# Three attention mixers and their feed-forward layers over 256 tokens

A Trainium2 kernel in Tile, and a series of changes to it. Each change is traced through the code, then its result is given.

The kernel runs 256 tokens of width 1024 through `mixer1`, `ffn1`, `moba`, `ffn2(0)`, `mla` and `ffn2(1)`, and keeps the activations feature-major in eight `[P, T]` tiles. Weight units pass through the rotating tags "raw", "whi" and "wlo", and `unit` prepares up to three units ahead of the one in use. Operands are split into a high and a low F32R part, and three matmuls per product accumulate in PSUM. Each attention head writes its scores and an additive mask, multiplied by `self.identr`, into one PSUM tile (two, `S` and `W`, in `nsa`), which VectorE and ScalarE turn into probabilities. PE instructions keep the order of the code, Tile orders the other engines and makes all semaphores, and each stage opens its own PSUM pool of eight slots.

## The inputs

The reference program's inputs, by name, type and shape:

~~~text
x: float32 [1, 256, 1024]
norm1_g: float32 [1024]
w_in: float32 [1024, 7344]
rnn_conv_w: float32 [4, 1344]
rnn_conv_b: float32 [1344]
rg_w_a: float32 [16, 84, 84]
rg_b_a: float32 [1344]
rg_w_x: float32 [16, 84, 84]
rg_b_x: float32 [1344]
lru_lambda: float32 [1344]
w_rnn_out: float32 [1344, 1024]
q_norm_g: float32 [64]
k_cmp_norm_g: float32 [64]
k_slc_norm_g: float32 [64]
k_win_norm_g: float32 [64]
cmp_pe_k: float32 [32, 64]
cmp_w1_k: float32 [2048, 128]
cmp_w2_k: float32 [128, 64]
cmp_pe_v: float32 [32, 64]
cmp_w1_v: float32 [2048, 128]
cmp_w2_v: float32 [128, 64]
w_attn_out: float32 [1024, 1024]
w_out: float32 [1024, 1024]
norm2_g: float32 [1024]
w_up: float32 [1024, 6144]
ffn_conv_w: float32 [3, 6144]
ffn_conv_b: float32 [6144]
w_down: float32 [3072, 1024]
norm_mix_2: float32 [2, 1024]
norm_ffn_2: float32 [2, 1024]
norm_final_2: float32 [1024]
a_w_qkv_2: float32 [1, 1024, 3072]
a_w_o_2: float32 [1, 1024, 1024]
b_w_in_2: float32 [1, 1024, 672]
b_q_norm_2: float32 [1, 384]
b_w_uq_2: float32 [1, 384, 1536]
b_kv_norm_2: float32 [1, 256]
b_w_ukv_2: float32 [1, 256, 2048]
b_w_o_2: float32 [1, 1024, 1024]
c_w_qkv_2: float32 [0, 1024, 9216]
c_w_o_2: float32 [0, 1024, 1024]
d_w_qkv_2: float32 [0, 1024, 3072]
d_w_o_2: float32 [0, 1024, 1024]
ffn_w_gate_2: float32 [2, 1024, 2816]
ffn_conv_w_2: float32 [2, 3, 2816]
ffn_conv_b_2: float32 [2, 2816]
ffn_w_up_2: float32 [2, 1024, 2816]
ffn_w_down_2: float32 [2, 2816, 1024]
~~~

## The kernel

This version passes the check below. Parts that the changes do not touch are left out, as marked.

~~~python
from contextlib import ExitStack
import numpy as np
import concourse.bass as bass
import concourse.tile as tile
from concourse import mybir
F32 = mybir.dt.float32
F32R = mybir.dt.float32r
AF = mybir.ActivationFunctionType
ALU = mybir.AluOpType
AX = mybir.AxisListType
P = 128
T = 256
D = 1024
NX = D // P
HD = 64
NH = 16
DR = 1344
NR = 11
RB = 84
DF1 = 3072
DF2 = 2816
NF1 = DF1 // P
NF2 = DF2 // P
EPS = 1e-6
WU = 1024
NEG = -1e30
QL, KL, RP = 384, 256, 32
W_RX, W_RG, W_Q = 0, DR, 2 * DR
W_KC = W_Q + D
W_VC, W_KS, W_VS, W_KW, W_VW = (W_KC + 256 * i for i in range(1, 6))
W_G = W_VW + 256
W_MR = W_G + 3 * NH
W_MA = W_MR + D
PAR = [
# ... lines 35 to 41 left out
PO = {}
# ... lines 43 to 46 left out
NPAR = _o
CST = [
# ... lines 49 to 51 left out
CO = {}
# ... lines 53 to 56 left out
NCST = _o
def _cols(v):
    v = np.asarray(v, np.float32).reshape(-1)
    n = -(-v.size // P)
    out = np.zeros(n * P, np.float32)
    out[: v.size] = v
    return out.reshape(n, P).T
def _dup(v):
    v = np.asarray(v, np.float32)
    return np.concatenate([v, v])[:, None]
# ... lines 67 to 94 left out
def _band_used(m):
    lo, hi = m * P, min((m + 1) * P, DR)
    k0, k1 = lo // RB * RB, -(-hi // RB) * RB
    return [k for k in (m - 1, m, m + 1) if 0 <= k < NR and k * P < k1 and (k + 1) * P > k0]
# ... lines 99 to 128 left out
class Net:
    def __init__(self, tc, I, out, dbg=None):
        self.tc, self.nc, self.I, self.out = tc, tc.nc, I, out
        self.dbg = dbg or (lambda *a: None)
        self.n = 0
    def t(self, pool, shape, tag, dt=F32, bufs=None):
        self.n += 1
        kw = {} if bufs is None else {"bufs": bufs}
        return pool.tile(list(shape), dt, tag=tag, name=f"{tag}_{self.n}", **kw)
    def ps(self, shape, tag="mm"):
        self.n += 1
        return self.psum.tile(list(shape), F32, tag=tag, bufs=self.psb[tag], name=f"{tag}_{self.n}")
    def mm(self, out, l, r, start, stop):
        self.nc.tensor.matmul(out, l, r, start=start, stop=stop, skip_group_check=True)
    def par(self, name, i=0, n=1):
        o = PO[name] + i
        return self.part[:, o : o + n]
    def c(self, name):
        o, n = CO[name]
        return self.cst[:, o : o + n]
    def plan(self, specs):
        self.specs += specs
    @staticmethod
    def _view(t, shape):
        v = t[:, : int(np.prod(shape))]
        if len(shape) == 2:
            v = v.rearrange("p (a b) -> p a b", b=shape[1])
        elif len(shape) == 3:
            v = v.rearrange("p (a b c) -> p a b c", b=shape[1], c=shape[2])
        return v
    def _prep(self):
        key, shape, loads, parts, oshape = self.specs[self.si]
        self.si += 1
        nc = self.nc
        raw = self.t(self.wp, [P, WU], "raw", bufs=self.wb[0])
        hi = self.t(self.wp, [P, WU], "whi", F32R, bufs=self.wb[1])
        lo = self.t(self.wp, [P, WU], "wlo", F32R, bufs=self.wb[2])
        rv = self._view(raw, shape)
        for dst, src in loads:
# ... lines 168 to 179 left out
    def unit(self, key):
        while self.si < len(self.specs) and len(self.ready) < 1 + self.ahead:
            self._prep()
        k, h, l = self.ready.pop(0)
        assert k == key, (k, key)
        return h, l
    @staticmethod
    def spec(key, src, k0, nk, c0, ncol, parts=None, oshape=None, step=None):
        out = []
        step = step or max(1, WU // (oshape or ncol))
        for c in range(0, nk, step):
            n = min(step, nk - c)
            s = src[(k0 + c) * P : (k0 + c + n) * P, c0 : c0 + ncol].rearrange("(k p) c -> p k c", p=P)
            out.append((f"{key}.{c}", (n, ncol), [(lambda v: v, s)], parts, oshape and (n, oshape)))
        return out
# ... lines 195 to 204 left out
    def chunks(self, key, nk):
        c = 0
        while c < nk:
            h, l = self.unit(f"{key}.{c}")
            yield c, h, l
            c += h.shape[1]
# ... lines 211 to 219 left out
    def tm_tiles(self, p, key, xs, n=None):
        nk = len(xs)
        for c, h, l in self.chunks(key, nk):
            m = h.shape[1]
            for t in range(2):
                s = slice(t * P, (t + 1) * P)
                self.tm(p[:, t, :n], [(a[:, s], b[:, s]) for a, b in xs[c : c + m]], [h[:, k, :] for k in range(m)],
                        [l[:, k, :] for k in range(m)], first=(c == 0 and t == 0), last=(c + m == nk))
    def fm(self, out, lh, ll, xs, first=True, last=True):
        n = len(lh)
        for i in range(n):
            xh, xl = xs[i]
            self.mm(out, lh[i], xh, first and i == 0, False)
            self.mm(out, lh[i], xl, False, False)
            self.mm(out, ll[i], xh, False, last and i == n - 1)
    def tm(self, out, xs, rh, rl, first=True, last=True):
        n = len(xs)
        for i in range(n):
            xh, xl = xs[i]
            self.mm(out, xh, rh[i], first and i == 0, False)
            self.mm(out, xh, rl[i], False, False)
            self.mm(out, xl, rh[i], False, last and i == n - 1)
    def split(self, hi, lo, src, scale=None):
        nc = self.nc
        if scale is None:
            nc.scalar.activation(hi, src, AF.Copy)
            nc.vector.tensor_sub(lo, src, hi.bitcast(F32))
        else:
            nc.scalar.activation(hi, src, AF.Identity, scale=scale)
            nc.vector.scalar_tensor_tensor(lo, src, scale, hi.bitcast(F32), op0=ALU.mult, op1=ALU.subtract)
# ... lines 250 to 266 left out
    def xs(self):
        return list(zip(self.xh, self.xl))
    def rstd_of(self, msum, n, cols, scale=1.0):
        nc = self.nc
        m = self.t(self.sp, [P, cols], f"ms{cols}", bufs=2)
        nc.vector.tensor_scalar(m, msum, scale / n, EPS, op0=ALU.mult, op1=ALU.add)
        r = self.t(self.sp, [P, cols], f"rs{cols}", bufs=2)
        nc.gpsimd.tensor_tensor(r, m, self.mhalf[:, 0:1].to_broadcast([P, cols]), op=ALU.pow)
        return r
    def norm_stats(self):
        p = self.ps([P, 2])
        for j in range(2):
            self.mm(p[:, j : j + 1], self.acc[:, j * P : (j + 1) * P], self.c("ones"), True, True)
        self.rt = self.rstd_of(p, D, 2)
    def bcast(self, out, cols):
        for j, a in enumerate(cols):
            self.mm(out[:, j * P : (j + 1) * P], a, self.c("ident"), True, True)
    def norm_bcast(self):
        p = self.ps([P, T])
        self.bcast(p, [self.rt[:, j : j + 1].to_broadcast([P, P]) for j in range(2)])
        self.rb = self.t(self.sp, [P, T], "rb", bufs=2)
        self.nc.vector.tensor_copy(self.rb, p)
    def rb2(self, n=2):
        return self.rb[:, None, :].to_broadcast([P, n, T])
    def run_units(self, jobs, norm=True):
        pend = []
        for i, (prod, evac) in enumerate(jobs):
            r = prod()
            if norm and i < 2:
                pend.append((evac, r))
                if i == 0:
                    self.norm_stats()
                else:
                    self.norm_bcast()
                    for e, a in pend:
                        e(a)
            else:
                evac(r)
    def pair(self, key, tiles=(P, P)):
        def prod():
            p = self.ps([P, 2, T])
            self.fm_tiles([p[:w, j, :] for j, w in enumerate(tiles)], key, self.xs())
            return p
        return prod
    def build(self):
        tc, nc, I = self.tc, self.nc, self.I
        self.specs, self.si, self.ready, self.ahead = [], 0, [], 3
        self.wb = (5, 4, 4)
        with ExitStack() as ctx:
            cp = ctx.enter_context(tc.tile_pool(name="cp", bufs=1))
            self.wp = ctx.enter_context(tc.tile_pool(name="wp", bufs=1))
            self.xp = ctx.enter_context(tc.tile_pool(name="xp", bufs=1))
            self.sp = ctx.enter_context(tc.tile_pool(name="sp", bufs=1))
            ctx.enter_context(tc.manual_schedule(engines={mybir.EngineType.PE}))
            self.plan_all()
            self.cst = self.t(cp, [P, NCST], "cst")
            self.part = self.t(cp, [P, NPAR], "par")
            xin = []
            for h in range(2):
                xi = self.t(self.wp, [P, WU], "raw", bufs=self.wb[0]).rearrange("p (a b) -> p a b", a=2)
                nc.sync.dma_start(xi, I["x"][:, h * 512 : (h + 1) * 512].rearrange("(j p) c -> p j c", p=P))
                xin.append(xi)
            nc.scalar.dma_start(self.cst, I["cst"])
            nc.scalar.dma_start(self.part, I["par"])
            self.mhalf = self.t(cp, [P, 1], "mhalf")
            nc.vector.memset(self.mhalf, -0.5)
            self.zero = self.t(cp, [P, 256], "zero")
            nc.vector.memset(self.zero, 0.0)
            self.identr = self.t(cp, [P, P], "identr", F32R)
            nc.scalar.activation(self.identr, self.c("ident"), AF.Copy)
            mk = self.t(self.wp, [P, WU], "raw", bufs=self.wb[0])[:, :544]
            nc.scalar.dma_start(mk, I["msk"])
            self.maskr = self.t(cp, [P, 544], "maskr", F32R)
            nc.scalar.activation(self.maskr, mk, AF.Copy)
            self.m0r, self.m1r, self.m2r = self.maskr[:, :144], self.maskr[:, 144:288], self.maskr[:, 288:544]
            self.psb = {"mm": 3, "S": 2, "pT": 2, "o": 1}
            with tc.tile_pool(name="ps1", bufs=1, space=bass.MemoryType.PSUM) as self.psum:
                self.x = []
                for i in range(NX):
                    p = self.ps([P, T], "mm")
                    for j in range(2):
                        nc.tensor.transpose(p[:, j * P : (j + 1) * P], xin[i // 4][:, j, i % 4 * P : (i % 4 + 1) * P], self.c("ident"))
                    x = self.t(self.xp, [P, T], f"x{i}")
                    nc.vector.tensor_copy(x, p)
                    self.x.append(x)
                    self.norm_feed(i, x, "n1")
                self.mixer1()
            with tc.tile_pool(name="ps2", bufs=1, space=bass.MemoryType.PSUM) as self.psum:
                self.psb = {"mm": 8}
                self.ffn1()
            with tc.tile_pool(name="ps3", bufs=1, space=bass.MemoryType.PSUM) as self.psum:
                self.psb = {"mm": 3, "S": 2, "pT": 2, "o": 1}
                self.moba()
            with tc.tile_pool(name="ps4", bufs=1, space=bass.MemoryType.PSUM) as self.psum:
                self.psb = {"mm": 8}
                self.ffn2(0)
            with tc.tile_pool(name="ps5", bufs=1, space=bass.MemoryType.PSUM) as self.psum:
                self.psb = {"mm": 3, "S": 2, "pT": 2, "o": 1}
                self.mla()
            with tc.tile_pool(name="ps6", bufs=1, space=bass.MemoryType.PSUM) as self.psum:
                self.psb = {"mm": 8}
                self.ffn2(1)
        assert self.si == len(self.specs) and not self.ready
# ... lines 370 to 373 left out
        def cols(name, src, c0, n, nk=NX, w=256):
            for j in range(-(-n // w)):
                p(S(f"{name}{j}", src, 0, nk, c0 + w * j, min(w, n - w * j)))
# ... lines 377 to 452 left out
    def plan_ffn2(self, l):
        I, S = self.I, self.spec
        wg, wu, wd = I["ffn_w_gate"][l], I["ffn_w_up"][l], I["ffn_w_down"][l]
        for j in range(11):
            self.plan(S(f"f{l}g{j}", wg, 0, 8, 256 * j, 256) + S(f"f{l}u{j}", wu, 0, 8, 256 * j, 256))
        for j in range(4):
            self.plan(S(f"f{l}d{j}", wd, 0, NF2, 256 * j, 256))
    def mixer1(self):
        self.stage = "x1"
        tc, nc, I = self.tc, self.nc, self.I
        with tc.tile_pool(name="m1", bufs=1) as mp:
# ... lines 464 to 474 left out
            with tc.tile_pool(name="rn", bufs=1) as rp, tc.tile_pool(name="cm", bufs=1) as kp:
# ... lines 476 to 485 left out
            with tc.tile_pool(name="at", bufs=1) as ap:
# ... lines 487 to 554 left out
    def rg_evac(self, j):
        nc = self.nc
        def f(p):
            if j == 0:
                self.G = self.t(self.rp, [P, NR, T], "rn", bufs=5)
                nc.gpsimd.memset(self.G[64:, 10, :], 0.0)
            n, pp = (2, P) if j < 5 else (1, 64)
            nc.vector.tensor_mul(self.G[:pp, 2 * j : 2 * j + n, :], p[:pp, :n], self.rb2(n)[:pp])
        return f
    def rnn_scan(self):
# ... lines 565 to 567 left out
        A = self.t(rp, [P, NR, T], "rn", bufs=5)
# ... lines 569 to 572 left out
        H = self.t(rp, [P, NR, T], "rn", bufs=5)
# ... lines 574 to 599 left out
    def compress(self, kp):
        nc = self.nc
        hid = {}
        for n, pe, w in (("kc", "pek", "w1k"), ("vc", "pev", "w1v")):
            kk = self.kcf[n]
            X = self.t(kp, [P, 16, 4, 15], "tk", bufs=5)
# ... lines 606 to 611 left out
            XH = self.t(kp, [P, 16, 60], "tk", F32R, bufs=5)
            XL = self.t(kp, [P, 16, 60], "tk", F32R, bufs=5)
# ... lines 614 to 641 left out
        for a in range(2):
# ... lines 643 to 645 left out
            self.split(self.vcmp[0][r, :, c], self.vcmp[1][r, :, c], src)
        self.mm(p[:60, 1, 0:1], sq[0:64, :], self.c("ones")[0:64], True, True)
        m = self.t(kp, [60, 1], "cm_m")
        nc.vector.tensor_scalar(m, p[:60, 1, 0:1], 1.0 / HD, EPS, op0=ALU.mult, op1=ALU.add)
# ... lines 650 to 652 left out
    def compress_tail(self, kp):
        nc = self.nc
        r, ks = self.cmp_tail
        p = self.ps([P, 2, T])
        self.mm(p[:, 1, :60], r[:, 0:1].to_broadcast([60, P]), self.c("ident")[:60, :60], True, True)
        kn = self.t(kp, [P, 60], "ckn")
        nc.vector.tensor_mul(kn, p[:, 1, :60], ks)
# ... lines 660 to 668 left out
        def evac(i, n):
            def f(p):
                sq = self.t(kp, [P, 2, T], "ksq", bufs=2)
                nc.scalar.activation(sq, p, AF.Square)
                kr = self.t(kp, [P, 2, T], "kraw", bufs=2)
                nc.scalar.activation(kr, p, AF.Identity, scale=self.gains[:, i + 1 : i + 2])
                tmp[n] = (sq, kr)
            return f
        self.run_units([(self.pair(n + "0"), evac(i, n)) for i, n in enumerate(("ks", "kw"))], norm=False)
        self.kfin = tmp
    def keys_fin(self, kp):
# ... lines 680 to 683 left out
        for b, n in enumerate(("ks", "kw")):
            sq = self.kfin[n][0]
            for q in range(2):
                for t in range(2):
                    self.mm(s[:, t, b, q, :], sq[:, q, t * P : (t + 1) * P], self.c("bones"), True, True)
        sv = self.scale_tok(kp, p[:, 0, :16].rearrange("p (t c) -> p t c", t=2), 8, HD, 1.0, "k")
        return sv.rearrange("p t c -> p (t c)")
# ... lines 691 to 720 left out
        def tok(key, n):
            def prod():
                p = self.ps([P, 2, T])
                self.tm_tiles(p, key, self.xs(), n)
                return p
            return prod
        def evac(dst):
            def f(p):
                for t in range(2):
                    v = self.t(kp, [P, 4, 1, HD], "vf", bufs=2)
                    nc.scalar.activation(v.rearrange("p g a d -> p (g a d)"), p[:, t, :], AF.Identity, scale=self.rt[:, t : t + 1])
                    o = [x[:, t].rearrange("p g (u d) -> p g u d", u=2) for x in dst]
                    self.split(o[0], o[1], v.to_broadcast([P, 4, 2, HD]))
            return f
        def gates(p):
            h = self.t(kp, [P, 2], "hrt")
            nc.vector.tensor_scalar(h, self.rt, 0.5, None, op0=ALU.mult)
            for t in range(2):
                o = self.gate[:, :, :, 1 - t]
                src = p[:, t, :48].rearrange("p (h b) -> p h b", b=3)
                nc.scalar.activation(o, src, AF.Tanh, scale=h[:, t : t + 1])
            nc.vector.tensor_scalar(self.gate, self.gate, 0.5, 0.5, op0=ALU.mult, op1=ALU.add)
# ... lines 743 to 751 left out
    def queries(self, ap):
        nc = self.nc
        Q = self.Q = {}
        def proj(j):
            p = self.ps([P, 2, T])
            self.fm_tiles([p[:, 0, :], p[:, 1, :]], f"q{j // 2}{j % 2}", self.xs())
            sq = self.t(ap, [P, 2, T], "ksq", bufs=2)
            nc.scalar.activation(sq, p, AF.Square)
            hl = [self.t(ap, [P, 2, T], f"q{i}", F32R, bufs=2) for i in range(2)]
            self.split(hl[0], hl[1], p)
            Q[j] = hl + [sq]
        def scale(j):
            sq = Q[j].pop()
            p = self.ps([P, 2, 2, 2])
            for t in range(2):
                for r in range(2):
                    self.mm(p[:, t, r, :], sq[:, r, t * P : (t + 1) * P], self.c("bones"), True, True)
            r = self.scale_tok(ap, p.rearrange("p t r u -> p t (r u)"), 4, HD, HD ** -0.5, "q")
            s = self.t(ap, [P, 4, 2], "sqt", bufs=2)
# ... lines 771 to 774 left out
    def rnn_out(self):
# ... lines 776 to 788 left out
        self.dbg("yr", self.yr)
    def mm_scores(self, out, q, k, first=True):
        for i, ((qh, ql), (kh, kl)) in enumerate(zip(q, k)):
            self.mm(out, qh, kh, first and i == 0, False)
            self.mm(out, qh, kl, False, False)
            self.mm(out, ql, kh, False, False)
    def pT_split(self, pool, pt, dst, i, n):
        self.split(dst[0][:n, i, :], dst[1][:n, i, :], pt)
    def nsa(self, ap):
# ... lines 798 to 826 left out
            f = lambda t: t.rearrange("p a b -> p (a b)")
            if w == "mr":
                nc.scalar.activation(m, m, AF.Tanh, scale=0.5)
                nc.vector.scalar_tensor_tensor(f(self.yr[:, s]), f(m), 1.0, f(self.yr[:, s]), op0=ALU.add, op1=ALU.mult)
            else:
                nc.scalar.activation(self.mga[:, s], m, AF.Tanh, scale=0.5)
            yield
        def fill_units():
            qproj(1)
            yield
            qscale(1)
            yield from mg_unit("mr", None, 0)
            yield from mg_unit("mr", None, 1)
            qproj(2)
            yield
            qscale(2)
            yield from mg_unit("mr", None, 2)
            yield from mg_unit("mr", None, 3)
            qproj(3)
            yield
            qscale(3)
            for j in range(4):
                yield from mg_unit("ma", self.mga, j)
        fill = fill_units()
        def head(hh):
            ab, ur = divmod(hh, 4)
            (a, b), (u, r) = divmod(ab, 2), divmod(ur, 2)
            return ab, a, b, u, r
        def scores(hh):
            ab, a, b, u, r = head(hh)
            g = 2 * a + u
            rows = slice(64 * u, 64 * u + 64)
            qh, ql = (self.Q[ab][i][rows, r, :] for i in range(2))
            q0, q1 = [(qh[:, :P], ql[:, :P])], [(qh[:, P:], ql[:, P:])]
            kh, kl = (self.kslc[i][rows, a, :] for i in range(2))
            S = self.ps([P, 512], "S")
            self.mm_scores(S[:, 0:272], q1, [(kh, kl)])
            self.mm(S[:, 128:272], self.identr, self.m1r, False, True)
            self.mm_scores(S[:, 272:416], q0, [(kh[:, :144], kl[:, :144])], False)
            self.mm(S[:, 272:416], self.identr, self.m0r, False, True)
            kh, kl = (self.kwin[i][rows, a, :] for i in range(2))
            W = self.ps([P, 512], "S")
            self.mm_scores(W[:, 0:256], q1, [(kh, kl)])
            self.mm_scores(W[:, 256:384], q0, [(kh[:, :P], kl[:, :P])], False)
            self.mm(W[:, 128:384], self.identr, self.m2r, False, True)
            nm = self.t(ap, [P, 3, 2], "nm", bufs=3)
            mx = lambda o, x, axis=AX.X: nc.vector.reduce_max(o, x, axis=axis, negate=True)
            s1 = lambda t: t[:, 0:288].rearrange("p (a b) -> p a b", b=144)[:, :, :P]
            cm = S[:, 128:416]
            cmv = bass.AP(tensor=cm.tensor, offset=cm.offset, ap=[list(cm.ap[0]), [272, 2], [1, 16]])
            mx(nm[:, 0, 0:1], s1(S), AX.XY)
            mx(nm[:, 0, 1:2], S[:, 272:400])
            mx(nm[:, 1, 0:1], W[:, 0:256])
            mx(nm[:, 1, 1:2], W[:, 256:384])
            mx(nm[:, 2, :], cmv)
            nc.vector.tensor_scalar(nm[:, 2, :], nm[:, 2, :], 1e20, None, op0=ALU.min)
            sq = self.Q[ab][2][:, 2 * r + u, :]
            nb = self.t(ap, [P, 3, 2], "nb", bufs=3)
            nc.vector.tensor_mul(nb, nm, sq[:, None, :].to_broadcast([P, 3, 2]))
            sums = self.t(ap, [P, 3, 2], "sums", bufs=3)
            Ps = self.t(ap, [P, 416], "Ps", bufs=2)
            Pw = self.t(ap, [P, 384], "Pw", bufs=2)
            def ex(o, i, b, t):
                nc.scalar.activation(o, i, AF.Exp, scale=sq[:, t : t + 1], bias=nb[:, b, t : t + 1], accum_out=sums[:, b, t : t + 1])
            ex(s1(Ps), s1(S), 0, 0)
            ex(Ps[:, 272:400], S[:, 272:400], 0, 1)
            ex(Ps[:, 128:144], S[:, 128:144], 2, 0)
            ex(Ps[:, 400:416], S[:, 400:416], 2, 1)
            ex(Pw[:, 0:256], W[:, 0:256], 1, 0)
            ex(Pw[:, 256:384], W[:, 256:384], 1, 1)
            rc = self.t(ap, [P, 3, 2], "rc", bufs=3)
            nc.vector.tensor_scalar(sums, sums, 1e-30, None, op0=ALU.max)
            nc.vector.reciprocal(rc, sums)
            h = 4 * g + 2 * b + r
            nc.vector.tensor_mul(rc[:, 0:2], rc[:, 0:2], self.gate[:, h, 1:3, :])
            nc.vector.tensor_mul(rc[:, 2], rc[:, 2], self.gate[:, h, 0, :])
            sca = lambda o, i, b, t: nc.vector.tensor_scalar(o, i, rc[:, b, t : t + 1], None, op0=ALU.mult)
            sca(s1(Ps), s1(Ps), 0, 0)
            sca(Ps[:, 272:400], Ps[:, 272:400], 0, 1)
            sca(Pw[:, 0:256], Pw[:, 0:256], 1, 0)
            sca(Pw[:, 256:384], Pw[:, 256:384], 1, 1)
            pcc = pc[(hh // 2) % 2]
# ... lines 909 to 934 left out
        def pv(j, pt):
# ... lines 936 to 938 left out
            O = self.ps([P, 2, T], "o")
            first = True
            for key, v in (("s", self.vslc), ("w", self.vwin)):
                th, tl = pt[key]
# ... lines 943 to 953 left out
            self.mm(O, vh, cl, False, False)
            self.mm(O, vl, ch, False, True)
            for u in range(2):
                rr = slice(64 * u, 64 * u + 64)
# ... lines 958 to 996 left out
    def out_proj(self, name, xs, gname):
        nc = self.nc
        for j in range(4):
            p = self.ps([P, 2, T])
            self.fm_tiles([p[:, 0, :], p[:, 1, :]], f"{name}{j}", xs)
            for i in range(2):
                self.residual(2 * j + i, p[:, i, :], gname)
    def residual(self, i, p, gname):
        self.nc.vector.tensor_add(self.x[i], self.x[i], p)
        self.dbg(f"{self.stage}.{i}", self.x[i])
        self.norm_feed(i, self.x[i], gname)
    def conv3(self, fp, u, tag, w, nt, i, b):
        nc = self.nc
        a = self.t(fp, [P, T], tag, bufs=4)
        nc.scalar.activation(a, u, AF.Identity, scale=self.par(w, 2 * nt + i), bias=self.par(b, i))
        for k in (1, 0):
            sh = 2 - k
            nc.vector.scalar_tensor_tensor(a[:, sh:], u[:, : T - sh], self.par(w, k * nt + i), a[:, sh:], op0=ALU.mult, op1=ALU.add)
        return a
    def down(self, name, hid, gname):
        self.out_proj(name, hid, gname)
    def ffn1(self):
        self.stage = "x2"
        tc, nc = self.tc, self.nc
        with tc.tile_pool(name="f1", bufs=1) as fp:
            hid = []
            gl = {}
            def evac_g(j):
                def f(p):
                    u = self.t(fp, [P, 2, T], "u", bufs=3)
                    nc.vector.tensor_mul(u, p, self.rb2())
                    for i in range(2):
                        a = self.conv3(fp, u[:, i, :], "cg", "fcw", 48, 2 * j + i, "fcb")
                        nc.scalar.activation(a, a, AF.Gelu_apprx_tanh)
                        gl[2 * j + i] = a
                return f
            def evac_v(j):
                def f(p):
                    u = self.t(fp, [P, 2, T], "u", bufs=3)
                    nc.vector.tensor_mul(u, p, self.rb2())
                    for i in range(2):
                        a = self.conv3(fp, u[:, i, :], "cv", "fcw", 48, 24 + 2 * j + i, "fcb")
                        m = 2 * j + i
                        nc.vector.tensor_mul(a, a, gl.pop(m))
                        hh, hl = self.t(fp, [P, T], f"hh{m}", F32R), self.t(fp, [P, T], f"hl{m}", F32R)
                        self.split(hh, hl, a)
                        hid.append((hh, hl))
                return f
            jobs = []
            for j in range(12):
                jobs += [(self.pair(f"ug{j}"), evac_g(j)), (self.pair(f"uv{j}"), evac_v(j))]
            self.run_units(jobs)
            self.down("dn", hid, "mix0")
    def ffn2(self, l):
        self.stage = "x4"
        tc, nc, I = self.tc, self.nc, self.I
        with tc.tile_pool(name=f"f2{l}", bufs=1) as fp:
            hid = []
            gl = {}
            if l == 1:
                gfin = self.t(fp, [P, D], "gfin")
                nc.gpsimd.dma_start(gfin, I["norm_final"].to_broadcast([P, D]))
                xtm = self.t(fp, [P, 2, D], "xtm")
            def evac_g(j):
                def f(p):
                    u = self.t(fp, [P, 2, T], "u", bufs=3)
                    nc.vector.tensor_mul(u, p, self.rb2())
                    g = self.t(fp, [P, 2, T], "gl", bufs=3)
                    for i in range(2):
                        a = self.conv3(fp, u[:, i, :], "cg", f"f2w{l}", NF2, 2 * j + i, f"f2b{l}")
                        nc.scalar.activation(g[:, i, :], a, AF.Gelu)
                    gl[j] = g
                return f
            def evac_u(j):
                def f(p):
                    g = gl.pop(j)
                    nc.vector.tensor_mul(g, g, self.rb2())
                    nc.vector.tensor_mul(g, g, p)
                    hh, hl = self.t(fp, [P, 2, T], f"hh{j}", F32R), self.t(fp, [P, 2, T], f"hl{j}", F32R)
                    self.split(hh, hl, g)
                    for i in range(2):
                        hid.append((hh[:, i, :], hl[:, i, :]))
                return f
            jobs = []
            for j in range(11):
                jobs += [(self.pair(f"f{l}g{j}"), evac_g(j)), (self.pair(f"f{l}u{j}"), evac_u(j))]
            self.run_units(jobs)
            if l == 0:
                self.down("f0d", hid, "mix1")
                return
            for i in range(NX):
                p = self.ps([P, 2, P])
                for t in range(2):
                    nc.tensor.transpose(p[:, t, :], self.x[i][:, t * P : (t + 1) * P], self.c("ident"))
                nc.vector.tensor_copy(xtm[:, :, i * P : (i + 1) * P], p)
            ss = self.t(fp, [P, 2, 4], "ss")
            for j in range(4):
                p = self.ps([P, 2, T])
                self.tm_tiles(p, f"f1d{j}", hid)
                y = xtm[:, :, 256 * j : 256 * j + 256]
                nc.vector.tensor_add(y, y, p)
                for t in range(2):
                    sq = self.t(fp, [P, T], "cg", bufs=4)
                    nc.scalar.activation(sq, y[:, t, :], AF.Square, accum_out=ss[:, t, j : j + 1])
            st = self.t(fp, [P, 2], "st")
            nc.vector.reduce_sum(st, ss, axis=AX.X)
            r = self.rstd_of(st, D, 2)
            for t in range(2):
                for h in range(2):
                    s = slice(512 * h, 512 * h + 512)
                    nc.vector.scalar_tensor_tensor(xtm[:, t, s], xtm[:, t, s], r[:, t : t + 1], gfin[:, s], op0=ALU.mult, op1=ALU.mult)
                    (nc.sync if h == 0 else nc.scalar).dma_start(self.out[t * P : (t + 1) * P, s], xtm[:, t, s])
    def plain_head(self, ap, q, k, sq):
        nc = self.nc
        S = self.ps([P, 384], "S")
        cut = lambda x, a, b: [(h[:, a:b], l[:, a:b]) for h, l in x]
        self.mm_scores(S[:, 0:256], cut(q, P, T), k)
        self.mm_scores(S[:, 256:384], cut(q, 0, P), cut(k, 0, P), False)
        self.mm(S[:, 128:384], self.identr, self.m2r, False, True)
        nm = self.t(ap, [P, 2], "nm", bufs=3)
        nc.vector.reduce_max(nm[:, 0:1], S[:, 0:256], axis=AX.X, negate=True)
        nc.vector.reduce_max(nm[:, 1:2], S[:, 256:384], axis=AX.X, negate=True)
        nb = self.t(ap, [P, 2], "nb", bufs=3)
        if isinstance(sq, float):
            nc.vector.tensor_scalar(nb, nm, sq, None, op0=ALU.mult)
        else:
            nc.vector.tensor_mul(nb, nm, sq)
        sums = self.t(ap, [P, 2], "sums", bufs=3)
        Pp = self.t(ap, [P, 384], "Pp", bufs=3)
        for t, s in ((0, slice(0, 256)), (1, slice(256, 384))):
            nc.scalar.activation(Pp[:, s], S[:, s], AF.Exp, scale=sq if isinstance(sq, float) else sq[:, t : t + 1],
                                 bias=nb[:, t : t + 1], accum_out=sums[:, t : t + 1])
        rc = self.t(ap, [P, 2], "rc", bufs=3)
        nc.vector.reciprocal(rc, sums)
        for t, s in ((0, slice(0, 256)), (1, slice(256, 384))):
            nc.vector.tensor_scalar(Pp[:, s], Pp[:, s], rc[:, t : t + 1], None, op0=ALU.mult)
        return Pp
    def plain_trans(self, ap, pt, i, Pp):
        if i == 0:
            pt["t"] = [self.t(ap, [P, 2, 384], f"pt{x}", F32R, bufs=2) for x in range(2)]
        p = self.ps([P, 384], "pT")
        for o, c in ((0, 256), (128, 0), (256, 128)):
            self.nc.tensor.transpose(p[:, o : o + P], Pp[:, c : c + P], self.c("ident"))
        self.split(pt["t"][0][:, i, :], pt["t"][1][:, i, :], p)
        if i == 1:
            return pt["t"]
    def plain_pv(self, v, pt, oT):
        O = self.ps([P, 2, T], "o")
        th, tl = pt
        for kb in range(2):
            cs = slice(0, 256) if kb == 0 else slice(256, 384)
            o = O if kb == 0 else O[:, :, P:]
            self.mm(o, v(0, kb), th[:, :, cs], kb == 0, False)
            self.mm(o, v(0, kb), tl[:, :, cs], False, False)
            self.mm(o, v(1, kb), th[:, :, cs], False, kb == 1)
        for u in range(2):
            rr = slice(64 * u, 64 * u + 64)
            self.split(oT[0][rr], oT[1][rr], O[rr, u, :])
    def moba(self):
        self.stage = "x3"
        tc, nc = self.tc, self.nc
        with tc.tile_pool(name="m2", bufs=1) as ap:
            V = [self.t(ap, [P, 2, D], f"V{i}", F32R) for i in range(2)]
            oT = [[self.t(ap, [P, T], f"o{j}{i}", F32R) for i in range(2)] for j in range(8)]
            def vprod(j):
                def f():
                    p = self.ps([P, 2, T])
                    self.tm_tiles(p, f"av{j}", self.xs())
                    return p
                return f
            def vevac(j):
                def f(p):
                    for t in range(2):
                        s = slice(256 * j, 256 * j + 256)
                        self.split(V[0][:, t, s], V[1][:, t, s], p[:, t, :], self.rt[:, t : t + 1])
                return f
            self.run_units([(vprod(j), vevac(j)) for j in range(4)])
            cosr = self.t(ap, [P, T], "cosr")
            sinr = self.t(ap, [P, T], "sinr")
            nc.vector.tensor_mul(cosr, self.c("cos64"), self.rb)
            nc.vector.tensor_mul(sinr, self.c("sin64"), self.rb)
            qk, tmp = {}, {}
            def proj(j):
                p = self.ps([P, 2, T])
                self.fm_tiles([p[:, 0, :], p[:, 1, :]], f"aqk{j}", self.xs())
                s = self.t(ap, [P, 2, T], "qks", bufs=2)
                nc.scalar.activation(s, p, AF.Copy)
                tmp[j] = s
            def rope(j):
                s = tmp.pop(j)
                p = self.ps([P, 2, T])
                self.mm(p, self.c("rot64"), s, True, True)
                b2 = lambda t: t[:, None, :].to_broadcast([P, 2, T])
                nc.vector.tensor_mul(s, s, b2(cosr))
                r = self.t(ap, [P, 2, T], "qkr", bufs=2)
                nc.vector.tensor_mul(r, p, b2(sinr))
                nc.vector.tensor_add(s, s, r)
                hl = [self.t(ap, [P, 2, T], f"qk{x}", F32R, bufs=2) for x in range(2)]
                self.split(hl[0], hl[1], s)
                qk[j] = hl
            def scores(h):
                j, u = divmod(h, 2)
                rr = slice(64 * u, 64 * u + 64)
                a = qk[j]
                return self.plain_head(ap, [(a[0][rr, 0, :], a[1][rr, 0, :])], [(a[0][rr, 1, :], a[1][rr, 1, :])], HD ** -0.5)
            ptd = {}
            trans = lambda h, st: self.plain_trans(ap, ptd, h % 2, st)
            pv = lambda j, pt: self.plain_pv(lambda i, kb: V[i][:, kb, P * j : P * j + P], pt, oT[j])
            def fill():
                for j in range(2, 8):
                    proj(j)
                    yield
                    rope(j)
                    yield
            proj(0)
            proj(1)
            rope(0)
            rope(1)
            self.head_pipe(NH, scores, trans, pv, fill())
            self.out_proj("awo", [(a, b) for a, b in oT], "ffn0")
    def mla(self):
        self.stage = "x5"
        tc, nc = self.tc, self.nc
        with tc.tile_pool(name="m3", bufs=1) as ap:
            oT = [[self.t(ap, [P, T], f"o{j}{i}", F32R) for i in range(2)] for j in range(8)]
            cq, ckv, sqs = [], [], []
            st = {}
            def cq_evac(p, i):
                h, l = (self.t(ap, [P, T], f"cq{i}{x}", F32R) for x in range(2))
                self.split(h, l, p, self.par("bq", i))
                cq.append((h, l))
                s = self.t(ap, [P, T], f"cqs{i}")
                nc.scalar.activation(s, p, AF.Square)
                sqs.append(s)
            def ckv_evac(p, i):
                c = self.t(ap, [P, T], f"ckv{i}")
                nc.scalar.activation(c, p, AF.Copy)
                ckv.append(c)
                s = self.t(ap, [P, T], f"cks{i}")
                nc.scalar.activation(s, p, AF.Square)
                sqs.append(s)
            p0 = self.ps([P, 2, T])
            self.fm_tiles([p0[:, 0, :], p0[:, 1, :]], "bi0", self.xs())
            self.norm_stats()
            cq_evac(p0[:, 0, :], 0)
            cq_evac(p0[:, 1, :], 1)
            p1 = self.ps([P, 2, T])
            self.fm_tiles([p1[:, 0, :], p1[:, 1, :]], "bi1", self.xs())
            self.norm_bcast()
            cq_evac(p1[:, 0, :], 2)
            ckv_evac(p1[:, 1, :], 0)
            p2 = self.ps([P, 2, T])
            self.fm_tiles([p2[:, 0, :], p2[:, 1, :]], "bi2", self.xs())
            ckv_evac(p2[:, 0, :], 1)
            krs = self.t(ap, [P, T], "krs")
            nc.scalar.activation(krs, p2[:, 1, :], AF.Copy)
            self.r2 = self.t(ap, [P, 2], "r2")
            nc.vector.tensor_mul(self.r2, self.rt, self.rt)
            cosr = self.t(ap, [P, T], "cosr")
            sinr = self.t(ap, [P, T], "sinr")
            nc.vector.tensor_mul(cosr, self.c("cos32"), self.rb)
            nc.vector.tensor_mul(sinr, self.c("sin32"), self.rb)
# ... lines 1259 to 1279 left out
            def rope(s, cos, sin, dst):
                p = self.ps([P, 2, T])
                self.mm(p[:, 0, :], self.c("rot32"), s, True, True)
                nc.vector.tensor_mul(s, s, cos)
                r = self.t(ap, [P, T], "rpr", bufs=2)
                nc.vector.tensor_mul(r, p[:, 0, :], sin)
                nc.vector.tensor_add(s, s, r)
                self.split(dst[0], dst[1], s)
            def kv_norm():
                p = self.ps([P, T])
                self.bcast(p, [st["r"][:, t, 1:2].to_broadcast([P, P]) for t in range(2)])
                for i in range(2):
                    nc.vector.tensor_mul(ckv[i], ckv[i], p)
                    h, l = (self.t(ap, [P, T], f"kvn{i}{x}", F32R) for x in range(2))
                    self.split(h, l, ckv[i], self.par("bkv", i))
                    kv.append((h, l))
            G = {}
# ... lines 1297 to 1309 left out
            def q_rope(g):
                qr = [self.t(ap, [P, T], f"qr{x}", F32R, bufs=2) for x in range(2)]
                rope(G[g]["qrs"], self.c("cos32"), self.c("sin32"), qr)
                G[g]["qr"] = qr
# ... lines 1314 to 1335 left out
            def fill():
                for g in range(1, 4):
                    yield
                    q_proj(g)
                    yield
                    q_rope(g)
                    kv_proj(g)
                    yield
                    yield
# ... lines 1345 to 1352 left out
            ptd = {}
            trans = lambda h, s_: self.plain_trans(ap, ptd, h % 2, s_)
            def pv(j, pt):
                v = G[j // 2]["v"]
                c = slice(P * (j % 2), P * (j % 2) + P)
                self.plain_pv(lambda i, kb: v[i][:, kb, c], pt, oT[j])
            self.head_pipe(NH, scores, trans, pv, fill())
            self.out_proj("bwo", [(a, b) for a, b in oT], "ffn1")
_RAW = {
    "w_in": "w_in", "cmp_w1_k": "cmp_w1_k", "cmp_w1_v": "cmp_w1_v", "cmp_w2_k": "cmp_w2_k", "cmp_w2_v": "cmp_w2_v",
    "w_rnn_out": "w_rnn_out", "w_attn_out": "w_attn_out", "w_out": "w_out", "w_up": "w_up", "w_down": "w_down",
    "ffn_w_gate": "ffn_w_gate_2", "ffn_w_up": "ffn_w_up_2", "ffn_w_down": "ffn_w_down_2",
}
_FIRST = {
    "a_w_qkv": "a_w_qkv_2", "a_w_o": "a_w_o_2", "b_w_in": "b_w_in_2", "b_w_uq": "b_w_uq_2", "b_w_ukv": "b_w_ukv_2",
    "b_w_o": "b_w_o_2",
}
def arrays_of(inputs):
    i = {k: np.asarray(v) for k, v in inputs.items()}
    a = {k: i[v] for k, v in _RAW.items()}
    a.update({k: i[v][0] for k, v in _FIRST.items()})
    a["x"] = i["x"][0]
    a["norm_final"] = i["norm_final_2"].reshape(1, D)
    a["band_a"] = _pack_band(i["rg_w_a"])
    a["band_x"] = _pack_band(i["rg_w_x"])
    a["par"] = _pack_par(i)
    a["cst"], a["msk"] = _constants()
    return {k: np.ascontiguousarray(v) for k, v in a.items()}
def kernel(**inputs):
    import concourse.bacc as _bacc
    from concourse.bass_utils import run_bass_kernel_spmd as _run
    arrays = arrays_of(inputs)
    nc = _bacc.Bacc("TRN2", target_bir_lowering=False, num_devices=1)
    I = {
        k: nc.dram_tensor(f"in_{k}_dram", list(v.shape), mybir.dt.from_np(v.dtype), kind="ExternalInput").ap()
        for k, v in arrays.items()
    }
    out = nc.dram_tensor("out_0_dram", [T, D], F32, kind="ExternalOutput").ap()
    with tile.TileContext(nc) as tc:
        Net(tc, I, out).build()
    r = _run(nc, [{f"in_{k}_dram": v for k, v in arrays.items()}], core_ids=[0])
    return r.results[0]["out_0_dram"].reshape(1, T, D)
~~~

## The check

Each version is built for the chip and then run in the instruction-level simulator with its race detector on. The run must end, and the outputs must be finite and agree with the reference within bounds. A version can fail by a data race (a PSUM bank conflict among them), a semaphore race, a deadlock, NaN or inf, wrong values, a read of memory that it has not written, or a refusal by the build. The simulator fills memory that was never written with NaN and refuses most reads of bytes that still belong to an earlier tile. Tile gives a tile its slot at its first write; tiles of one tag take their slots in the order in which the code first writes them, while other ready work may be reordered; a deadlock over slots is found when the kernel is built.

## Change 1, to the kernel above

~~~diff
--- before.py
+++ after.py
@@ -317,8 +317,8 @@
             self.wp = ctx.enter_context(tc.tile_pool(name="wp", bufs=1))
             self.xp = ctx.enter_context(tc.tile_pool(name="xp", bufs=1))
             self.sp = ctx.enter_context(tc.tile_pool(name="sp", bufs=1))
-            ctx.enter_context(tc.manual_schedule(engines={mybir.EngineType.PE}))
             self.plan_all()
+            self.wpools = [(self.wp, self.wb)]
             self.cst = self.t(cp, [P, NCST], "cst")
             self.part = self.t(cp, [P, NPAR], "par")
             xin = []
~~~

The change removes the `tc.manual_schedule` context for the PE engine, so Tile orders the matmuls, and stores a `self.wpools` list. Two things are to be checked: whether each bank's `start=True` matmul still runs before the matmuls that accumulate in that bank, and whether the tags with few slots, such as "S", "o" and "raw", still get their slots without a deadlock under the new order.

PSUM tiles are padded to one 2 KiB bank, and 3 + 2 + 2 + 1 slots, or 8 of "mm", make the eight banks, so live tiles never share one. Within a tile Tile keeps every pair of accesses to one bank in traced order, two matmuls by PE's queue order alone, disjoint columns such as `W[:, 0:256]` and `W[:, 256:384]` included. The Trainium skill's page "TensorE: Matmul & The Clock Gate" says that matmuls start and complete in program order. Each start therefore stays ahead of the matmuls that accumulate behind it.

The kernel above builds with PE held to code order, so one complete order exists. Removing the context only takes edges away, and tiles of one tag are still first written in code order. Whatever ready work runs early, take the first instruction of that complete order not yet issued. Its inputs are done, its tag has seen at least the same releases, and no later tile of the tag holds a slot. It can issue, so "S" with 2, "o" with 1 and "raw" with 5 close no circle. `self.wpools` is a Python list and takes no slot.

Verdict: it passes the check.

Result: the version passed the check.

## Change 2, to the kernel above

~~~diff
--- before.py
+++ after.py
@@ -867,7 +867,7 @@
             kh, kl = (self.kwin[i][rows, a, :] for i in range(2))
             W = self.ps([P, 512], "S")
             self.mm_scores(W[:, 0:256], q1, [(kh, kl)])
-            self.mm_scores(W[:, 256:384], q0, [(kh[:, :P], kl[:, :P])], False)
+            self.mm_scores(W[:, 256:384], q0, [(kh[:, :P], kl[:, :P])])
             self.mm(W[:, 128:384], self.identr, self.m2r, False, True)
             nm = self.t(ap, [P, 3, 2], "nm", bufs=3)
             mx = lambda o, x, axis=AX.X: nc.vector.reduce_max(o, x, axis=axis, negate=True)
~~~

In `nsa`'s `scores`, the change drops the `False` argument from the second `mm_scores` into `W`, so its first matmul on `W[:, 256:384]` carries `start=True`. Two things are to be checked: whether the `self.m2r` matmul on `W[:, 128:384]` adds to the scores in `W[:, 256:384]`, and whether it also adds to the scores already in `W[:, 128:256]`.

`W` is `[P, 512]` in F32, exactly one 2 KiB bank, and its matmuls write all 128 partitions. PE runs them in code order: three on `W[:, 0:256]`, three on `W[:, 256:384]`, then `self.m2r` on `W[:, 128:384]` with `start=False`. The second group's first matmul now starts afresh and sets the bits of columns 256 to 383. The mask matmul finds them set, so it adds there, and the first place holds.

The Trainium skill's page "PSUM — Partial Sum Buffer" says that a start clears the bits of the whole bank on the quadrants it writes and leaves the data. Columns 0 to 255 thus keep their scores with clear bits. No later matmul sets them before the mask, which overwrites where a bit is clear. Columns 128 to 255 then hold the mask alone.

Those columns are the scores of `q1`, query rows 128 to 255, against the second 128 keys. `mx(nm[:, 1, 0:1], W[:, 0:256])` and `ex(Pw[:, 0:256], W[:, 0:256], 1, 0)` read them, so the window softmax of these rows is wrong, and no error is raised.

Verdict: it gives wrong values.

Result: the version gave wrong values.

~~~text
output 0 (1, 256, 1024): relative error 3.819e-01 (under 2e-2 is asked for); farthest at (0, 181, 641): 1.8796113729476929 for -6.2122483253479
~~~

## Change 3, to the kernel above

~~~diff
--- before.py
+++ after.py
@@ -862,7 +862,7 @@
             S = self.ps([P, 512], "S")
             self.mm_scores(S[:, 0:272], q1, [(kh, kl)])
             self.mm(S[:, 128:272], self.identr, self.m1r, False, True)
-            self.mm_scores(S[:, 272:416], q0, [(kh[:, :144], kl[:, :144])], False)
+            self.mm_scores(S[:, 272:416], q0, [(kh[:, :144], kl[:, :144])])
             self.mm(S[:, 272:416], self.identr, self.m0r, False, True)
             kh, kl = (self.kwin[i][rows, a, :] for i in range(2))
             W = self.ps([P, 512], "S")
~~~

In `nsa`'s `scores`, the change drops the `False` argument from the second `mm_scores` into `S`, so its first matmul on `S[:, 272:416]` carries `start=True`. Two things are to be checked: whether every matmul into `S[:, 0:272]`, the `self.m1r` mask included, precedes that start, and whether the later `self.m0r` matmul addresses only columns whose bits the new group has set.

Four matmuls write `S[:, 0:272]`: the three of `self.mm_scores(S[:, 0:272], q1, [(kh, kl)])` and the `self.m1r` one on `S[:, 128:272]`. All four stand in the code before the group on `S[:, 272:416]`. PE keeps code order here, and matmuls complete in that order. When the new start clears the bits of the bank, scores and mask are already summed. The Trainium skill's page "PSUM — Partial Sum Buffer" says that a start clears bits and not data. Columns 0 to 271 keep their sums, and nothing accumulates there afterwards.

The new group writes columns 272 to 415, which are 144, and its first matmul overwrites them and sets their bits. The two remaining score matmuls add. `self.m0r` is `self.maskr[:, :144]`, and its matmul addresses `S[:, 272:416]`, the same 144 columns, so every element is added to a set bit.

The readers `s1(S)`, `S[:, 272:400]` and `cmv` lie inside columns 0 to 415, and all find complete sums.

Verdict: it passes the check.

Result: the version passed the check.

## Change 4, to the kernel above

~~~diff
--- before.py
+++ after.py
@@ -1217,7 +1217,7 @@
     def mla(self):
         self.stage = "x5"
         tc, nc = self.tc, self.nc
-        with tc.tile_pool(name="m3", bufs=1) as ap:
+        with tc.tile_pool(name="m3", bufs=1, reuse_waits="tile") as ap:
             oT = [[self.t(ap, [P, T], f"o{j}{i}", F32R) for i in range(2)] for j in range(8)]
             cq, ckv, sqs = [], [], []
             st = {}
@@ -1388,7 +1388,7 @@
         for k, v in arrays.items()
     }
     out = nc.dram_tensor("out_0_dram", [T, D], F32, kind="ExternalOutput").ap()
-    with tile.TileContext(nc) as tc:
+    with tile.TileContext(nc, schedule_with_timeline_sim=True) as tc:
         Net(tc, I, out).build()
     r = _run(nc, [{f"in_{k}_dram": v for k, v in arrays.items()}], core_ids=[0])
     return r.results[0]["out_0_dram"].reshape(1, T, D)
~~~

The change opens `mla`'s pool "m3" with `reuse_waits="tile"` and builds the `TileContext` with `schedule_with_timeline_sim=True`. Two things are to be checked: whether the first write of each "m3" tile still waits for every access to earlier tiles on the same bytes, and whether the order chosen for the other engines gets all slots without a deadlock against the manual PE order.

In the printed lines "m3" tiles are first written from PSUM or from what follows it: `cq_evac` and `ckv_evac` read `p0`, `p1` and `p2`, `cosr` and `sinr` read `self.rb`, and `plain_pv` splits `O` into `oT`. All of these depend on PE work from "bi0" onwards. PE stays in code order, so that work completes after the "f0d" matmuls, to which every "u", "gl", "cg", `hh` and `hl` access of the closed `ffn2(0)` pool leads. Beyond that, Tile makes one release per tile that depends on all its accessors, and `reuse_waits="tile"` takes the waits of reuse per tile. The first writes stay behind the old accesses.

The kernel above builds, so a complete order exists for these data dependences, slots and PE order, and in it the first writes already follow the old accesses. The timeline option reorders ready work, while tiles of one tag keep code order. At any point the first instruction of that complete order not yet issued has its inputs. Its tag has seen at least as many releases, and no later tile holds its slot. It can always issue, so no circle closes against the manual PE order.

Verdict: it passes the check.

Result: the version passed the check.

## Change 5, on top of change 3

~~~diff
--- before.py
+++ after.py
@@ -867,7 +867,7 @@
             kh, kl = (self.kwin[i][rows, a, :] for i in range(2))
             W = self.ps([P, 512], "S")
             self.mm_scores(W[:, 0:256], q1, [(kh, kl)])
-            self.mm_scores(W[:, 256:384], q0, [(kh[:, :P], kl[:, :P])], False)
+            self.mm_scores(W[:, 256:384], q0, [(kh[:, :P], kl[:, :P])])
             self.mm(W[:, 128:384], self.identr, self.m2r, False, True)
             nm = self.t(ap, [P, 3, 2], "nm", bufs=3)
             mx = lambda o, x, axis=AX.X: nc.vector.reduce_max(o, x, axis=axis, negate=True)
@@ -1111,7 +1111,7 @@
         S = self.ps([P, 384], "S")
         cut = lambda x, a, b: [(h[:, a:b], l[:, a:b]) for h, l in x]
         self.mm_scores(S[:, 0:256], cut(q, P, T), k)
-        self.mm_scores(S[:, 256:384], cut(q, 0, P), cut(k, 0, P), False)
+        self.mm_scores(S[:, 256:384], cut(q, 0, P), cut(k, 0, P))
         self.mm(S[:, 128:384], self.identr, self.m2r, False, True)
         nm = self.t(ap, [P, 2], "nm", bufs=3)
         nc.vector.reduce_max(nm[:, 0:1], S[:, 0:256], axis=AX.X, negate=True)
~~~

The change drops the `False` argument from the second `mm_scores` into `W` in `nsa`'s `scores` and into `S` in `plain_head`, so both groups open with `start=True`. Two things are to be checked: whether the `self.m2r` matmul still adds to the scores in `W[:, 128:256]`, and whether in `plain_head` it still adds to those in `S[:, 128:256]`.

`W` fills one 2 KiB bank, and all its matmuls write 128 partitions. After three matmuls on `W[:, 0:256]`, the group on `W[:, 256:384]` now begins with a start, which clears the bits of the whole bank and keeps the data. It sets only the bits of columns 256 to 383 again. `self.m2r` then covers `W[:, 128:384]` with `start=False`: it adds in 256 to 383 and overwrites in 128 to 255, where bits are clear. The scores of `q1`, query rows 128 to 255, against the second 128 keys are replaced by the mask.

`S` in `plain_head` has 384 F32 columns, 1536 bytes, in one bank. The order is the same three steps: scores in 0 to 255, a start on 256 to 383, the mask on 128 to 383. Columns 128 to 255 of `cut(q, P, T)` lose their scores too.

`build` calls `self.mixer1()` before `self.moba()`, so the fault in `W` is met first, and `plain_head` adds the second to activations already wrong. Both softmaxes read the bare mask, and nothing raises an error.

Verdict: it gives wrong values.

Result: the version gave wrong values.

~~~text
output 0 (1, 256, 1024): relative error 4.629e-01 (under 2e-2 is asked for); farthest at (0, 239, 62): -3.934783697128296 for 5.726929664611816
~~~

## Change 6, to the kernel above

~~~diff
--- before.py
+++ after.py
@@ -1050,7 +1050,7 @@
     def ffn2(self, l):
         self.stage = "x4"
         tc, nc, I = self.tc, self.nc, self.I
-        with tc.tile_pool(name=f"f2{l}", bufs=1) as fp:
+        with tc.tile_pool(name=f"f2{l}", bufs=1, reuse_waits="tile") as fp:
             hid = []
             gl = {}
             if l == 1:
@@ -1155,7 +1155,7 @@
     def moba(self):
         self.stage = "x3"
         tc, nc = self.tc, self.nc
-        with tc.tile_pool(name="m2", bufs=1) as ap:
+        with tc.tile_pool(name="m2", bufs=1, reuse_waits="tile") as ap:
             V = [self.t(ap, [P, 2, D], f"V{i}", F32R) for i in range(2)]
             oT = [[self.t(ap, [P, T], f"o{j}{i}", F32R) for i in range(2)] for j in range(8)]
             def vprod(j):
~~~

The change opens the pool of `ffn2` and the pool "m2" of `moba` with `reuse_waits="tile"`. Two things are to be checked: whether the first write of each tile in these pools still waits for every access to tiles of closed pools on the same bytes, and whether rotated tags such as "u", "gl" and "qks" still wait for the last reader of the tile they replace.

Every access in `ffn1`'s pool leads to the "dn" matmuls, every access in "m2" to the "awo" ones, and PE keeps code order. `V`, `cosr`, "qks" and what follows them in "m2" are written from "av" or "aqk" products or `self.rb`, behind "dn" on PE. "u" in `ffn2` is written from gate products, and `xtm` from transposes, behind the previous stage's matmuls. Only `gfin`, loaded by `nc.gpsimd.dma_start`, depends on no earlier product. Tile makes a release per tile that depends on all its accessors, and `reuse_waits="tile"` takes the waits of reuse per tile, so this DMA waits for each tile whose bytes it takes.

"u" has 3 slots, and each tile has six reads in `conv3`; the fourth "u" needs the release behind all six of an earlier one. "gl" has 3 slots, and its last reader is `self.split(hh, hl, g)` in `evac_u`. "qks" has 2: `proj(0)` and `proj(1)` fill them, and `proj(2)` needs the release behind `self.split(hl[0], hl[1], s)` of `rope(0)` or of `rope(1)`, which both stand earlier in the code. Each rotation waits for the last reader.

Verdict: it passes the check.

Result: the version passed the check.

## Change 7, to the kernel above

~~~diff
--- before.py
+++ after.py
@@ -1111,7 +1111,7 @@
         S = self.ps([P, 384], "S")
         cut = lambda x, a, b: [(h[:, a:b], l[:, a:b]) for h, l in x]
         self.mm_scores(S[:, 0:256], cut(q, P, T), k)
-        self.mm_scores(S[:, 256:384], cut(q, 0, P), cut(k, 0, P), False)
+        self.mm_scores(S[:, 256:384], cut(q, 0, P), cut(k, 0, P))
         self.mm(S[:, 128:384], self.identr, self.m2r, False, True)
         nm = self.t(ap, [P, 2], "nm", bufs=3)
         nc.vector.reduce_max(nm[:, 0:1], S[:, 0:256], axis=AX.X, negate=True)
~~~

In `plain_head`, which `moba` calls for each head, the change drops the `False` argument from the second `mm_scores`, so its first matmul on `S[:, 256:384]` carries `start=True`. Two things are to be checked: whether the scores in `S[:, 0:128]` keep their values after that start, and whether the `self.m2r` matmul on `S[:, 128:384]` adds to the scores in `S[:, 128:256]`.

`S` has 384 F32 columns, 1536 bytes, in a slot padded to one 2 KiB bank, and its matmuls write 128 partitions. For `moba`'s heads, PE runs three score matmuls on `S[:, 0:256]`, three on `S[:, 256:384]`, then the mask on `S[:, 128:384]`. The start that the second group now carries clears the bits of the whole bank and leaves the data. No later matmul addresses columns 0 to 127, so their scores keep their values.

Columns 128 to 255 also keep their data through that start, with clear bits, since the second group sets only 256 to 383. Then `self.mm(S[:, 128:384], self.identr, self.m2r, False, True)` arrives with `start=False`. It adds where a bit is set, in 256 to 383, and overwrites where it is clear, in 128 to 255. Those 128 columns now hold the mask alone.

They belong to `cut(q, P, T)`, query rows 128 to 255, against keys 128 to 255. `nc.vector.reduce_max(nm[:, 0:1], S[:, 0:256], axis=AX.X, negate=True)` and the `AF.Exp` over `slice(0, 256)` read them, so each head's softmax for these rows ignores half its scores, and nothing raises an error.

Verdict: it gives wrong values.

Result: the version gave wrong values.

~~~text
output 0 (1, 256, 1024): relative error 4.092e-01 (under 2e-2 is asked for); farthest at (0, 215, 587): -2.847792863845825 for -11.970338821411133
~~~
